# A change to a kernel

A Trainium2 kernel in raw Bass. Each change is traced through the code before it is run; then its result is given, and at the end why.

## The inputs

From the reference program:

~~~python
D_MODEL = 1024
BATCH = 1
SEQ = 512
DEPTH = 1
D_A = D_MODEL
K_A = 3
D_B = D_MODEL
K_B = 31
N_MEM = 256
N_HEADS = 4
HEAD_DIM = D_MODEL // N_HEADS
D_ATT = N_HEADS * HEAD_DIM
N_BRANCH = 3
D_FF = 2816
K_F = 3
EPS = 1e-6
IN_SPLITS = (3 * D_A, 3 * D_A + 2 * D_B, 3 * D_A + 2 * D_B + D_ATT)
D_IN = 3 * D_A + 2 * D_B + D_ATT + N_BRANCH * D_MODEL
N_MIXERS = 4
NEG = -1e30
BIG = 1e30
T5_BUCKETS = 32
T5_MAX_DIST = 128
ATTN_HEADS = 16
HEAD_DIM_2 = D_MODEL // ATTN_HEADS
KV_HEADS = 4
GQA = ATTN_HEADS // KV_HEADS
Q_BLOCK = 128
SWA_WINDOW = 128
RWKV_HEAD = 64
RWKV_HEADS = D_MODEL // RWKV_HEAD
RWKV_LORA_W = 64
RWKV_LORA_A = 64
RWKV_GN_EPS = 64e-5
NSA_CMP_LEN = 32
NSA_CMP_STRIDE = 16
NSA_CMP_HIDDEN = 128
NSA_SEL_LEN = 64
NSA_TOPK = 16
NSA_WINDOW = 512
NSA_SEL_QCHUNK = 64
LRU_WIDTH = 1280
LRU_BLOCKS = 16
LRU_BLOCK = LRU_WIDTH // LRU_BLOCKS
LRU_C = 8.0
CONV_WIDTH = 4
_drawn_inputs = setup_inputs
def setup_inputs(seed=0):
    out = dict(first_inputs(seed))
    for name, value in second_inputs(seed + 1).items():
        if name != "x":
            out[name + "_2"] = value
    return out
def setup_inputs(seed=0):
    import zlib
    import numpy as np
    out = dict(_drawn_inputs(seed))
    spreads = {}
    factors = {'norm_mix_g': 2.859,
     'norm_mem_g': 8.0,
     'b_gate': 8.0,
     'conv_b_bias': 4.177,
     'ln_b_g': 7.733,
     'ln_b_b': 8.0,
     'norm_ffn_g': 4.333,
     'norm_final_g': 2.913,
     'norm_g_2': 5.023,
     'a_sinks_2': 33.825}
    for name, (base, spread) in spreads.items():
        noise = np.random.default_rng([zlib.crc32(name.encode()), seed]).standard_normal(out[name].shape)
        drawn = base * np.exp(spread * noise) if base else spread * noise
        out[name] = __import__('jax').numpy.asarray(drawn.astype(out[name].dtype))
    for name, factor in factors.items():
        out[name] = (out[name] * factor).astype(out[name].dtype)
    return out
~~~

## The kernel

This version passes the check below. Parts that the changes do not touch are left out, as marked.

~~~python
from contextlib import ExitStack
import concourse.bass as bass
from concourse import mybir
F32 = mybir.dt.float32
F32R = mybir.dt.float32r
ALU = mybir.AluOpType
ACT = mybir.ActivationFunctionType
AX_X = mybir.AxisListType.X
P = 128
SEQ = 512
D = 1024
KT = D // P
MEM = 256
# ... lines 14 to 17 left out
EPS = 1e-6
NEG = -1e30
UNIT = KT * P
SLOTS = 4
# ... lines 22 to 31 left out
R_QKV = 47
R_Z = 50
# ... lines 34 to 39 stand in the diff
CONV_ENDS = 3
LN_MEAN = 4
LN_CENTRE = {5: (0, 1), 6: (2, 3), 7: (4, 5), 8: (6, 7)}
LN_TOTAL = 9
LN_ROOT = 10
LN_TILES = {11: (0, 1), 12: (2, 3), 13: (4, 5), 14: (6, 7)}
PARAMS = {}
# ... lines 47 to 52 left out
N_PARAMS = _at
N_MEM, N_X, N_LN, N_FFN, N_FINAL, N_LAST = range(6)
def build(nc, weights, x, mem, params, consts, table, onehot, out):
    with ExitStack() as ctx:
        base = 16512
        top = [0]
        def sb(name, shape, dt, kb=None):
            n = 4
            for v in shape[1:]:
                n *= v
            if kb is None:
                at = TEMPS + top[0]
                top[0] += (n + 31) // 32 * 32
            else:
                at = int(kb * 1024)
            return nc.alloc_sbuf_tensor_at(name, shape, dt, offset=base + at)
        TEMPS = 185 * 1024
        def sem(name):
            return ctx.enter_context(nc.semaphore(name))
# ... lines 72 to 74 left out
        h_high = sb("h_high", [P, KT, SEQ], F32R, 48)
        h_low = sb("h_low", [P, KT, SEQ], F32R, 64)
        long_u = sb("long_u", [P, KT, SEQ + 1], F32, 80)
        x_in = sb("x_in", [P, KT, SEQ], F32, 97)
# ... lines 79 to 96 left out
        x2 = sb("x2", [P, KT, SEQ], F32, 48)
        bias = sb("bias", [P, HEADS_B, 2 * P], F32, 64)
        y_res = sb("y_res", [P, KT, SEQ], F32, 80)
# ... lines 100 to 108 left out
        x3 = sb("x3", [P, KT, SEQ], F32, 129)
        result = sb("result", [P, KT, SEQ], F32, 153)
        probs = sb("probs", [P, 4, 2 * P], F32, 177)
        probs_t = sb("probs_t", [P, 2, SEQ], F32, 181)
        sw_probs = [probs, sb("sw_probs1", [P, 4, 2 * P], F32, 169)]
        sw_probs_t = [probs_t, sb("sw_probs_t1", [P, 2, SEQ], F32, 173)]
        par = sb("par", [P, N_PARAMS], F32)
        ones_sb = sb("ones_sb", [P, P], F32)
        ident_sb = sb("ident_sb", [P, P], F32, 96.25)
        gate = sb("gate", [P, 2, SEQ], F32)
        conv_acc = sb("conv_acc", [P, SEQ], F32)
        conv_sum = sb("conv_sum", [P, SEQ], F32)
# ... lines 121 to 129 stand in the diff
        short_t = gate[:, 1, :]
# ... lines 131 to 137 stand in the diff
        onehot_sb = sb("onehot_sb", [32, 3 * P], F32, 68)
        neg_sb = sb("neg_sb", [HEADS_B, 3 * P], F32, 70)
        ones, ident = ones_sb[:, :], ident_sb[:, :]
        def col(name, j):
            return par[:, bass.ds(j + PARAMS[name], 1)]
        acc = ctx.enter_context(nc.psum_tensor("acc", [P, SLOTS, SEQ], F32))
        side = ctx.enter_context(nc.psum_tensor("side", [P, 4, SEQ], F32))
# ... lines 145 to 154 left out
        par_landed = sem("par_landed")
# ... lines 156 to 158 left out
        sum_cleared = sem("sum_cleared")
# ... lines 160 to 165 stand in the diff
        act_low = sem("act_low")
# ... lines 167 to 205 left out
        gained_squared = sem("gained_squared")
# ... lines 207 to 212 stand in the diff
        sw_step = sem("sw_step")
# ... lines 214 to 218 left out
        sw_turned = sem("sw_turned")
# ... lines 220 to 230 left out
        def at_least(eng, s, n):
            if not isinstance(n, int) or n > 0:
                eng.wait_ge(s, n)
# ... lines 234 to 236 left out
        def take_window(act, it):
            p, n = it // 4, it % 4
            act.wait_ge(sw_pv, 2 * it + 2)
            act.activation(o2[:, 4 * p:4 * p + 4, n * P:(n + 1) * P],
                           acc[:, 2 + it % 2, :].rearrange("p (r c) -> p r c", r=4), ACT.Copy).then_inc(sw_out, 1)
        block = ctx.enter_context(nc.Block())
        @block.sync
        def _(sp):
# ... lines 245 to 248 left out
            for i in range(2):
                sp.dma_start(x_in[:, 4 * i:4 * i + 4, :], x[:, 4 * i:4 * i + 4, :]).then_inc(x_landed[i], 16)
# ... lines 251 to 254 left out
            for j in range(KT):
                sp.wait_ge(result_ready, j + 1)
                sp.dma_start(out[:, j, :], result[:, j, :]).then_inc(stored, 16)
# ... lines 258 to 266 stand in the diff
            pool.dma_start(x1[:, :, :], x).then_inc(x_again, 16)
# ... lines 268 to 281 left out
        def _(act):
# ... lines 283 to 290 left out
            def squares(norm, k, src, width, *waits):
                n = KT * norm + k
                for w in waits:
# ... lines 294 to 302 stand in the diff
                    act.activation(high[:, k, :], part[:, k % 2, 0:width], ACT.Copy).then_inc(act_high, 1)
            def gate_of(m, half, bias_col=None):
                act.wait_ge(unit_done, 4 * m + (2 * half + 1))
                at_least(act, taken[2 * half + 1], m)
                act.activation(gate[:, half, :], acc[:, 2 * half, :], ACT.Sigmoid,
                               bias=0.0 if bias_col is None else bias_col).then_inc(taken[2 * half], 1)
# ... lines 309 to 319 stand in the diff
                    ahead(m, s)
                    if m == 0:
                        for k in (2 * s, 2 * s + 1):
                            squares(N_X, k, x_in[:, k, :], SEQ, (x_landed[k // 4], 16))
                    if m < 2:
                        act.wait_ge(unit_done, 4 * m + s + 1)
                        act.activation(k_mem[:, 4 * m + s, :], acc[:, s, 0:MEM], ACT.Copy).then_inc(taken[s], 1)
                    elif s % 2 == 1:
                        act.wait_ge(unit_done, 4 * m + s + 1)
                        at = 4 * P * (m - 2) + 2 * P * (s // 2)
                        for t in range(2):
# ... lines 331 to 339 stand in the diff
                    if s % 2 == 1:
                        gate_of(m, s // 2)
            with act.Fori(R_Q, R_SHORT) as m:
                for s in range(SLOTS):
                    ahead(m, s)
                    act.wait_ge(unit_done, 4 * m + (s + 1))
                    act.activation(q[:, 4 * m + (s - 4 * R_Q), :], acc[:, s, :], ACT.Copy,
                                   scale=1.0 / 16).then_inc(taken[s], 1)
            def attend(head, stage):
                if stage == 1:
                    act.wait_ge(scores_done, head + 1)
                    act.wait_ge(row_max, head + 1)
                    for t in range(4):
                        act.activation(probs[:, t, :], side[:, t // 2, MEM * (t % 2):MEM * (t % 2) + MEM], ACT.Exp,
                                       bias=small[:, 0, t:t + 1], accum_out=small[:, 1, t:t + 1])\
                           .then_inc(exp_done, 1)
                if stage == 3:
                    act.wait_ge(probs_turned, head + 1)
                    at_least(act, pv_done, head)
                    act.activation(probs_t[:, 0, :], side[:, 2, :], ACT.Copy).then_inc(turned_act, 1)
                if stage == 5:
                    act.wait_ge(pv_done, head + 1)
                    for d in range(2):
                        act.activation(o_high[:, 2 * head + d, :], side[:, d, :], ACT.Copy)\
                           .then_inc(o_high_done, 1)
            def short_body(i):
# ... lines 366 to 371 stand in the diff
                        if tile == 0:
                            act.wait_ge(taken[1], R_SHORT)
                        act.activation(short_c, acc[:, s, :], ACT.Copy).then_inc(taken[s], 1)
                    if what == 2:
# ... lines 376 to 382 stand in the diff
                for s in range(SLOTS):
                    ahead(m, s)
                    if s % 2 == 1:
                        gate_of(m, s // 2, col("gate_b", 2 * m + (s // 2 - 2 * first + KT * branch)))
# ... lines 387 to 395 left out
            def ln_work(m, s):
                i = 4 * (m - R_MIX_C) + s
                if i in LN_CENTRE:
# ... lines 399 to 405 stand in the diff
                                   scale=col("ln_g", k)).then_inc(ln_silu, 1)
                    act.wait_ge(ln_silu, k + 1)
                    act.activation(yb_high[:, k, :], part[:, k % 2, :], ACT.Copy).then_inc(ln_high, 1)
# ... lines 409 to 412 left out
            def residual_round(m, first, norm, src):
                for s in range(SLOTS):
# ... lines 415 to 417 left out
                    at_least(act, square_added, n + (KT * norm - 1))
# ... lines 419 to 425 stand in the diff
                    ahead(m, s)
# ... lines 427 to 430 left out
                    at_least(act, ffn_mul, 2 * m + (half - 2 * R_UP - 1))
                    act.activation(ffn_y[s], acc[:, s, :], ACT.Copy, scale=col("ffn_w", w)).then_inc(ffn_first, 1)
                    if s % 2 == 1:
# ... lines 434 to 436 left out
                        act.activation(f_high[:, j, :], part[:, half, :], ACT.Copy).then_inc(ffn_high, 1)
# ... lines 438 to 440 left out
            def down_body(i):
                for e in range(12):
                    m, s, n = 3 * i + (R_DOWN + e // 4), e % 4, 4 * i + e // 3
                    ahead(m, s)
                    if e % 3 == 2:
                        act.wait_ge(taken[e // 3], i + (R_DOWN + 1))
                        at_least(act, square_added, n + (KT * N_FINAL - 1))
                        act.activation(square[:, e // 3 % 2, :], x2[:, n, :], ACT.Square).then_inc(squared, 1)
                        at_least(act, gained_added, n - 1)
                        act.activation(gate[:, e // 3 % 2, :], x2[:, n, :], ACT.Square, scale=col("g_final", n))\
                           .then_inc(gained_squared, 1)
# ... lines 452 to 459 stand in the diff
                    ahead(m, s)
                    act.wait_ge(unit_done, 4 * m + s + 1)
                    act.activation(q2[:, 4 * (m - R_QKV) + s, :], acc[:, s, :], ACT.Copy, scale=1.0 / 8)\
                       .then_inc(taken[s], 1)
            m = R_QKV + 2
            for s in range(SLOTS):
# ... lines 466 to 469 left out
                if s < 2:
                    act.activation(k2[:, s, :], acc[:, s, :], ACT.Copy).then_inc(taken[s], 1)
                else:
                    for t in range(2):
                        act.activation(v2[:, 2 * t:2 * t + 2, :],
                                       acc[:, 2 + t, :].rearrange("p (a c) -> p a c", a=2), ACT.Copy)\
                           .then_inc(taken[2 + t], 1)
            for m in range(R_Z, R_LAST):
                for s in range(SLOTS):
                    ahead(m, s)
                    act.wait_ge(unit_done, 4 * m + s + 1)
# ... lines 481 to 503 stand in the diff
                    act.activation(o2_high[:, k, :], part[:, k % 2, :], ACT.Copy).then_inc(gated_high, 1)
            take_window(act, KT - 1)
            for k in range(4, KT):
                act.wait_ge(gated, k + 1)
# ... lines 508 to 514 stand in the diff
                        used=None, ready=None):
                bank = s if bank is None else bank
                pe.wait_ge(weight_low, 4 * m + (s + 1))
                if first:
                    at_least(pe, taken[bank], uses(m) if used is None else used)
                for b, k in enumerate(blocks):
                    if ready:
                        pe.wait_ge(ready[0], ready[1] + k + 1)
                    for w, v in ((w_high, 0), (w_high, 1), (w_low, 0)):
                        mm = pe.matmul(acc[:, bank, 0:width], w[:, s, b * P:(b + 1) * P], moving[v][:, k, :],
                                       start=first and b == 0 and w is w_high and v == 0,
                                       stop=last and b == len(blocks) - 1 and w is w_low)
                mm.then_inc(unit_done, 1)
            def two(m, s, moving, ready, width=SEQ):
# ... lines 529 to 531 left out
                for k in range(KT):
                    pe.wait_ge(ready[0], ready[1] + k + 1)
                    for i in range(2):
                        for w, v in ((w_high, 0), (w_high, 1), (w_low, 0)):
                            mm = pe.matmul(acc[:, s + i, 0:width], w[:, s + i, k * P:(k + 1) * P],
                                           moving[v][:, k, :], start=k == 0 and w is w_high and v == 0,
                                           stop=k == KT - 1 and w is w_low)
                        if k == KT - 1:
                            mm.then_inc(unit_done, 1)
            def rows(m, s, still, tiles):
# ... lines 542 to 545 left out
                for t in range(tiles):
                    at = 2 * P * (t % half)
                    for k in range(KT):
                        for v, w in ((0, w_high), (0, w_low), (1, w_high)):
                            mm = pe.matmul(acc[:, s + t // half, at:at + 2 * P], still[v][:, k, t * P:(t + 1) * P],
                                           w[:, s:s + 2, k * P:(k + 1) * P], start=k == 0 and v == 0 and w is w_high,
                                           stop=k == KT - 1 and v == 1)
# ... lines 553 to 570 stand in the diff
            pe.wait_ge(act_low, 2 * KT)
# ... lines 572 to 574 left out
            def attend(head, stage):
                if stage == 0:
                    for s in range(SLOTS):
                        pe.wait_ge(taken[s], R_SHORT)
                    at_least(pe, o_low_done, 2 * head)
                    for t in range(4):
                        for d in range(2):
                            mm = pe.matmul(side[:, t // 2, MEM * (t % 2):MEM * (t % 2) + MEM],
                                           q[:, 2 * head + d, t * P:(t + 1) * P], k_mem[:, 2 * head + d, :],
                                           start=d == 0, stop=d == 1)
                    mm.then_inc(scores_done, 1)
                if stage == 2:
                    pe.wait_ge(probs_ready, 4 * head + 4)
                    at_least(pe, turned_act, head)
                    at_least(pe, turned_dve, head)
                    for t in range(4):
                        for b in range(2):
                            mm = pe.transpose(side[:, 2 + b, t * P:(t + 1) * P], probs[:, t, b * P:(b + 1) * P],
                                              ident)
                    mm.then_inc(probs_turned, 1)
                if stage == 4:
                    pe.wait_ge(turned_act, head + 1)
                    pe.wait_ge(turned_dve, head + 1)
                    for d in range(2):
                        for b in range(2):
                            mm = pe.matmul(side[:, d, :], v_mem[:, b, (2 * head + d) * P:(2 * head + d + 1) * P],
                                           probs_t[:, b, :], start=b == 0, stop=b == 1)
                    mm.then_inc(pv_done, 1)
# ... lines 603 to 614 left out
            for m in range(R_MIX_C, R_MIX_B):
                for s in range(SLOTS):
                    product(m, s, h if s % 2 == 0 else (o_high, o_low))
                    i = 4 * (m - R_MIX_C) + s
                    if i == LN_MEAN:
                        pe.wait_ge(conv_step, 32 * KT)
# ... lines 621 to 626 stand in the diff
            product(R_MIX_B, 3, (yb_high, yb_low))
# ... lines 628 to 631 left out
                product(R_OUT, s, (m_high, m_low))
# ... lines 633 to 638 stand in the diff
            with pe.Fori(R_UP + 1, R_DOWN) as m:
# ... lines 640 to 651 left out
            pe.matmul(side[0:HEADS_B, 2, 0:3 * P], table_sb[:, :], onehot_sb[:, :], start=True, stop=True)\
              .then_inc(strip_done, 1)
# ... lines 654 to 662 stand in the diff
                product(R_QKV + 1, s, xn)
# ... lines 664 to 672 left out
            def scores(step):
                g, p, at, n, blocks = window_of(step)
                at_least(pe, sw_step, 6 * (step - 2) + 4)
                for r in range(4):
                    mm = pe.matmul(side[:, 2 * (step % 2) + r // 2, MEM * (r % 2) + P * blocks[0]:MEM * (r % 2) + MEM],
                                   q2[at:at + 64, 4 * p + r, n * P:(n + 1) * P],
                                   k2[at:at + 64, p, (n - 1 + blocks[0]) * P:(n + 1) * P], start=True, stop=True)
                mm.then_inc(sw_scores, 1)
            def turn(step):
                blocks = window_of(step)[4]
                pe.wait_ge(sw_ready, step + 1)
                at_least(pe, sw_turned_act, step)
# ... lines 685 to 691 stand in the diff
                g, p, at, n, blocks = window_of(step)
                pe.wait_ge(sw_turned_act, step + 1)
                at_least(pe, sw_turned_dve, older(step + 1))
                at_least(pe, sw_out, step // 2 - 1)
                for b in blocks:
                    mm = pe.matmul(acc[at:at + 64, 2 + step // 2 % 2, :], v2[:, n - 1 + b, g * 64:(g + 1) * 64],
                                   sw_probs_t[step % 2][:, b, :], start=b == blocks[0], stop=b == 1)
# ... lines 699 to 712 stand in the diff
            for s in range(2, SLOTS):
                product(R_LAST, s, (o2_high, o2_low))
# ... lines 715 to 720 stand in the diff
                if isinstance(m, int) and m >= ROUNDS:
# ... lines 722 to 727 left out
            def clear_sum(n):
                dve.memset(sum_sq[:, :], 0.0).then_inc(sum_cleared, 1)
            def add_square(norm, k, slot, width=SEQ):
                n = k + KT * norm
                dve.wait_ge(squared, n + 1)
                at_least(dve, square_added, n)
                dve.wait_ge(sum_cleared, norm + 1)
# ... lines 735 to 748 stand in the diff
                dve.tensor_tensor(low[:, k, :], part[:, k % 2, 0:width], high[:, k, :].bitcast(F32), ALU.subtract)\
                   .then_inc(act_low, 1)
            def scale_all(norm, first, src, gain, high, low, width):
                dve.wait_ge(rstd_ready, norm + 1)
                for k in range(KT):
                    at_least(dve, act_low, first + k - 1)
# ... lines 755 to 759 left out
            def conv(tile, ops):
                for n in ops:
# ... lines 762 to 768 left out
                    if n == 0:
                        at_least(dve, conv_step, 32 * tile)
                        dve.tensor_scalar(conv_acc[:, :], long_u[:, tile, 0:SEQ], w, col("long_b", tile),
                                          ALU.mult, ALU.add).then_inc(conv_step, 1)
                    elif shift:
                        dve.wait_ge(conv_step, 32 * tile + n)
                        dve.scalar_tensor_tensor(conv_acc[:, shift:SEQ], long_u[:, tile, 1:SEQ + 1 - shift], w,
                                                 conv_acc[:, shift:SEQ], ALU.mult, ALU.add).then_inc(conv_step, 1)
                    else:
                        dve.wait_ge(conv_step, 32 * tile + n)
                        dve.scalar_tensor_tensor(long_u[:, tile, 1:SEQ + 1], long_u[:, tile, 1:SEQ + 1], w,
                                                 conv_acc[:, :], ALU.mult, ALU.add).then_inc(conv_step, 1)
            dve.memset(sum_sq[:, :], 0.0).then_inc(sum_cleared, 1)
            for k in range(KT):
                add_square(N_MEM, k, k % 2, MEM)
            dve.wait_ge(par_landed, 48)
# ... lines 785 to 788 left out
            for m in range(R_KV, R_LONG):
                for s in range(SLOTS):
                    ahead(m, s)
                    if m == 0:
                        add_square(N_X, 2 * s, 0)
# ... lines 794 to 803 stand in the diff
                    if s % 2 == 1:
# ... lines 805 to 807 left out
                        dve.tensor_tensor(long_u[:, 2 * m + (half - 2 * R_LONG), 1:SEQ + 1], acc[:, s, :],
                                          gate[:, half, :], ALU.mult).then_inc(taken[s], 1)
# ... lines 810 to 821 left out
            def attend(head, stage):
                if stage == 1:
                    dve.wait_ge(scores_done, head + 1)
                    dve.tensor_reduce(small[:, 0, :], side[:, 0:2, :].rearrange("p a (b c) -> p (a b) c", b=2),
                                      AX_X, ALU.max, negate=True).then_inc(row_max, 1)
                if stage == 2:
                    dve.wait_ge(exp_done, 4 * head + 4)
                    dve.reciprocal(small[:, 2, :], small[:, 1, :]).then_inc(recip_rows, 1)
                    dve.wait_ge(recip_rows, head + 1)
                    for t in range(4):
                        dve.tensor_scalar(probs[:, t, :], probs[:, t, :], small[:, 2, t:t + 1], None, ALU.mult)\
                           .then_inc(probs_ready, 1)
                if stage == 3:
                    dve.wait_ge(probs_turned, head + 1)
                    at_least(dve, pv_done, head)
                    dve.tensor_copy(probs_t[:, 1, :], side[:, 3, :]).then_inc(turned_dve, 1)
                if stage == 5:
                    dve.wait_ge(pv_done, head + 1)
                    for d in range(2):
                        dve.wait_ge(o_high_done, 2 * head + (d + 1))
                        dve.tensor_tensor(o_low[:, 2 * head + d, :], side[:, d, :],
                                          o_high[:, 2 * head + d, :].bitcast(F32), ALU.subtract)\
                           .then_inc(o_low_done, 1)
            def short_body(i):
                for e in range(12):
# ... lines 847 to 852 stand in the diff
                        dve.wait_ge(unit_done, 4 * m + (s + 1))
                        at_least(dve, short_step, n)
                        dve.tensor_tensor(short_t, acc[:, s, :], short_c, ALU.mult).then_inc(short_step, 1)
                        dve.wait_ge(short_step, n + 1)
                        dve.tensor_scalar(short_y, short_t, col("short_w", 3 * tile + 2), None, ALU.mult)\
# ... lines 858 to 864 left out
                    if what == 2:
                        dve.wait_ge(unit_done, 4 * m + (s + 1))
                        dve.wait_ge(taken[(s - 1) % 4], m + (1 if s else 0))
                        at_least(dve, short_low, tile - 1)
                        dve.tensor_tensor(part[:, t % 2, :], acc[:, s, :], short_y, ALU.mult).then_inc(short_step, 1)
                        dve.wait_ge(short_step, n + 4)
                        dve.memset(small[:, 5, 0:1], 0.0).then_inc(taken[s], 1)
# ... lines 872 to 878 stand in the diff
            def mix_round(m, first, kind, extra=None):
                for s in range(SLOTS):
                    ahead(m, s)
                    if s % 2 == 1:
# ... lines 883 to 889 left out
                        else:
# ... lines 891 to 896 left out
                            dve.memset(small[:, 5, 0:1], 0.0).then_inc(taken[s], 1)
# ... lines 898 to 903 left out
            def ln_work(m, s):
# ... lines 905 to 908 left out
                if i == LN_MEAN:
                    dve.wait_ge(mean_done, 1)
                    dve.tensor_scalar(mean[:, :], side[:, 2, :], 1.0 / D, None, ALU.mult).then_inc(mean_read, 1)
                    dve.wait_ge(mean_read, 1)
                if i in LN_CENTRE:
                    for k in LN_CENTRE[i]:
                        dve.tensor_tensor(long_u[:, k, 1:SEQ + 1], long_u[:, k, 1:SEQ + 1], mean[:, :],
                                          ALU.subtract).then_inc(centred, 1)
                    for k in LN_CENTRE[i]:
# ... lines 918 to 927 stand in the diff
                    dve.tensor_tensor(yb_low[:, k, :], part[:, k % 2, :], yb_high[:, k, :].bitcast(F32),
# ... lines 929 to 940 left out
            def residual_round(m, first, norm, dst, src):
                for s in range(SLOTS):
# ... lines 943 to 945 left out
                    dve.tensor_tensor(dst[:, n, :], acc[:, s, :], src[:, n, :], ALU.add).then_inc(taken[s], 1)
# ... lines 947 to 951 left out
            def up_round(m):
                for s in range(SLOTS):
# ... lines 954 to 959 left out
                    dve.scalar_tensor_tensor(y[:, 1:SEQ], acc[:, s, 0:SEQ - 1], col("ffn_w", w + 1), y[:, 1:SEQ],
                                             ALU.mult, ALU.add).then_inc(ffn_step, 1)
                    dve.wait_ge(ffn_step, 4 * m + (s + 1 - 4 * R_UP))
                    dve.scalar_tensor_tensor(y[:, 2:SEQ], acc[:, s, 0:SEQ - 2], col("ffn_w", w), y[:, 2:SEQ],
                                             ALU.mult, ALU.add).then_inc(taken[s], 1)
                    if s % 2 == 1:
# ... lines 966 to 968 left out
                        dve.tensor_tensor(part[:, half, :], ffn_y[s - 1], y, ALU.mult).then_inc(ffn_mul, 1)
# ... lines 970 to 989 left out
            dve.memset(sum_gained[:, :], 0.0).then_inc(gained_cleared, 1)
            dve.wait_ge(gained_cleared, 1)
            g_final = par[:, PARAMS["g_final"]:PARAMS["g_final"] + KT]
            g_second = par[:, PARAMS["g_second"]:PARAMS["g_second"] + KT]
            dve.tensor_tensor(gain2[:, :], g_final, g_second, ALU.mult).then_inc(gain2_done, 1)
            down_body(0)
            dve.wait_ge(strip_done, 1)
# ... lines 997 to 1035 stand in the diff
                                             bias[:, 4 * g + r, lo:], 1.0, NEG, ALU.add, ALU.max,
                                             sm[:, 3, r:r + 1]).then_inc(sw_step, 1)
                dve.wait_ge(sw_step, 6 * step + 4)
                sink = par[:, PARAMS["sinks"] + 4 * g:PARAMS["sinks"] + 4 * g + 4]
                dve.tensor_tensor(sm[:, 5, :], sm[:, 3, :], sink, ALU.max).then_inc(sw_step, 1)
                dve.wait_ge(sw_step, 6 * step + 5)
                dve.tensor_scalar(sm[:, 0, :], sm[:, 5, :], -1.0, None, ALU.mult).then_inc(sw_minus, 1)
# ... lines 1043 to 1049 stand in the diff
                dve.reciprocal(sm[:, 4, :], sm[:, 4, :]).then_inc(sw_recip, 1)
                dve.wait_ge(sw_recip, step + 1)
                dve.tensor_tensor(pr[:, :, lo:], pr[:, :, lo:],
                                  sm[:, 4, :].unsqueeze(2).broadcast_to((P, 4, 2 * P - lo)), ALU.mult)\
                   .then_inc(sw_ready, 1)
            def gate_tile(k):
                dve.wait_ge(sw_out, 4 * (k // 4) + 4)
                at_least(dve, gated_low, k - 1)
                dve.tensor_tensor(part[:, k % 2, :], o2[:, k, :], z[:, k, :], ALU.mult).then_inc(gated, 1)
            def gated_low_of(k):
                dve.wait_ge(gated_high, k + 1)
                dve.tensor_tensor(o2_low[:, k, :], part[:, k % 2, :], o2_high[:, k, :].bitcast(F32), ALU.subtract)\
                   .then_inc(gated_low, 1)
# ... lines 1063 to 1068 stand in the diff
                if step % 8 >= 2:
                    dve.wait_ge(sw_turned, step + 1)
                    at_least(dve, sw_pv, step - 1)
                    dve.tensor_copy(sw_probs_t[step % 2][:, 0, :], acc[:, 0, :]).then_inc(sw_turned_dve, 1)
                if step + 1 < 2 * KT:
                    normalised(step + 1)
                if step - 1 in GATE_EARLY:
# ... lines 1076 to 1083 stand in the diff
                    gated_low_of(k - 1)
            gated_low_of(KT - 1)
            for m in range(R_LAST, ROUNDS):
                residual_round(m, R_LAST, N_LAST, x3, y_res)
# ... lines 1088 to 1094 stand in the diff
    exact, buckets, far = 16, 32, 128
# ... lines 1096 to 1105 left out
def kernel(**inputs):
# ... lines 1107 to 1141 left out
    params = np.concatenate([
# ... lines 1143 to 1164 left out
~~~

## The check

Each version is built for the chip and then run in the instruction-level simulator with its race detector on. The run must end, and the outputs must be finite and agree with the reference within bounds. A version can fail by a data race, a semaphore race, a deadlock, NaN or inf, wrong values, a read of memory that it has not written, or a refusal by the build. The simulator fills memory that was never written with NaN and refuses most reads of bytes that still belong to an earlier tile. The race detector takes semaphore waits and drains, with what follows from them, as order. Queue order serves between TensorE's matmuls and transposes, except in the row-tile case below; on another engine it does not order a compute instruction's write after an earlier compute instruction's read, whatever the distance. It also counts as data races, when nothing orders them, two engines on one PSUM bank and 32-partition quadrant, reads included; two matmuls from different row tiles of one tiling mode into one bank and quadrant; and two Pool instructions in which different Q7 cores both read or both write the same 16 partitions, the cores being counted from each operand's start partition. A wait on an engine's compute instruction covers its earlier compute instructions. Most reads of SBUF or PSUM bytes last written under another tensor's name are refused, padding included.

## Change 1, to the kernel above

~~~diff
--- before.py
+++ after.py
@@ -34,6 +34,7 @@
 R_LAST = 52
 ROUNDS = 54
 DOWN_SKIPS = 4
+X_TILES = (6, 7, 9, 10, 11, 13, 14, 15)
 CONV_Q = 6
 CONV_SHORT = 108
 CONV_A = 5
@@ -121,9 +122,11 @@
         part = sb("part", [P, 2, SEQ], F32)
         square = sb("square", [P, 2, SEQ], F32)
         sum_sq = sb("sum_sq", [P, SEQ], F32)
-        rstd = sb("rstd", [P, SEQ], F32)
+        stat_col = sb("stat_col", [P, 8], F32)
+        root_col = sb("root_col", [P, 8], F32)
         small = sb("small", [P, 6, 4], F32)
-        sw_small = [small, sb("sw_small1", [P, 6, 4], F32)]
+        sw_small = [small, sb("sw_small1", [P, 6, 4], F32), sb("sw_small2", [P, 6, 4], F32)]
+        sw_probs.append(gate.rearrange("p a (b c) -> p (a b) c", b=2))
         gain2 = sb("gain2", [P, KT], F32)
         assert TEMPS + top[0] + base <= 229344, TEMPS + top[0] + base - 229344
         short_c = gate[:, 0, :]
@@ -131,7 +134,6 @@
         short_y = square[:, 0, :]
         mean = conv_sum
         sum_gained = conv_sum
-        rstd2 = conv_acc
         ffn_y = [gate[:, 0, :], gate[:, 1, :], conv_acc[:, :], conv_sum[:, :]]
         strip = sb("strip", [HEADS_B, 3 * P], F32, 64)
         table_sb = sb("table_sb", [32, HEADS_B], F32, 66)
@@ -160,6 +162,7 @@
         stat_done = sem("stat_done")
         stat_read = sem("stat_read")
         recip_done = sem("recip_done")
+        root_done = sem("root_done")
         rstd_ready = sem("rstd_ready")
         scaled = sem("scaled")
         act_high = sem("act_high")
@@ -207,6 +210,7 @@
         gained_added = sem("gained_added")
         gained_stat = sem("gained_stat")
         second_step = sem("second_step")
+        root2_done = sem("root2_done")
         rstd2_ready = sem("rstd2_ready")
         y_ready = sem("y_ready")
         sw_scores = sem("sw_scores")
@@ -258,9 +262,6 @@
             sp.wait_ge(stored, 16 * KT)
         @block.gpsimd
         def _(pool):
-            pool.dma_start(par[:, :], params).then_inc(par_landed, 16)
-            pool.dma_start(ones, consts[:, 0:P]).then_inc(par_landed, 16)
-            pool.dma_start(ident, consts[:, P:2 * P]).then_inc(par_landed, 16)
             pool.memset(long_u[:, :, 0:1], 0.0).then_inc(pads_set, 1)
             pool.memset(conv_sum[:, :], 0.0).then_inc(pads_set, 1)
             pool.wait_ge(ln_low, KT)
@@ -294,9 +295,9 @@
                     act.wait_ge(*w)
                 at_least(act, square_added, n - 1)
                 act.activation(square[:, k % 2, 0:width], src, ACT.Square).then_inc(squared, 1)
-            def root(norm, width):
+            def root(norm, n=SEQ // P):
                 act.wait_ge(recip_done, norm + 1)
-                act.activation(rstd[:, 0:width], rstd[:, 0:width], ACT.Sqrt).then_inc(rstd_ready, 1)
+                act.activation(root_col[:, 0:n], stat_col[:, 0:n], ACT.Sqrt).then_inc(root_done, 1)
             def high_tiles(first, high, width):
                 for k in range(KT):
                     act.wait_ge(scaled, first + k + 1)
@@ -309,11 +310,14 @@
             def x_high(k):
                 act.wait_ge(scaled, KT + k + 1)
                 act.activation(h_high[:, k, :], part[:, k % 2, :], ACT.Copy).then_inc(act_high, 1)
+            act.dma_start(ones, consts[:, 0:P]).then_inc(par_landed, 16)
+            act.dma_start(ident, consts[:, P:2 * P]).then_inc(par_landed, 16)
+            act.dma_start(par[:, :], params).then_inc(par_landed, 16)
             for k in range(KT):
                 squares(N_MEM, k, mem_in[:, k, :], MEM, (mem_landed[k // 4], 16))
             round_high(0, 0)
             round_high(0, 1)
-            root(N_MEM, MEM)
+            root(N_MEM, MEM // P)
             high_tiles(0, mem_high, MEM)
             for m in range(R_KV, R_LONG):
                 for s in range(SLOTS):
@@ -331,9 +335,9 @@
                             act.activation(v_mem[:, t, at:at + 2 * P], acc[:, s - 1 + t, 0:2 * P], ACT.Copy)\
                                .then_inc(taken[s - 1 + t], 1)
                     if m == 1 and s == 0:
-                        root(N_X, SEQ)
-                    if m in (1, 2):
-                        x_high(4 * (m - 1) + s)
+                        root(N_X)
+                    if 4 * m + s in X_TILES:
+                        x_high(X_TILES.index(4 * m + s))
             with act.Fori(R_LONG, R_Q) as m:
                 for s in range(SLOTS):
                     ahead(m, s)
@@ -366,6 +370,7 @@
                 for e in range(12):
                     m, s, tile, what = 3 * i + (R_SHORT + e // 4), e % 4, 4 * i + e // 3, e % 3
                     ahead(m, s)
+                    attend(2 * i + e // 6, e % 6)
                     if what == 0:
                         act.wait_ge(unit_done, 4 * m + (s + 1))
                         at_least(act, short_step, 4 * tile - 3)
@@ -376,7 +381,6 @@
                         act.wait_ge(short_step, 4 * tile + 4)
                         act.activation(ya_high[:, tile, :], part[:, e // 3 % 2, :], ACT.Copy)\
                            .then_inc(short_high, 1)
-                    attend(2 * i + e // 6, e % 6)
             for i in range(2):
                 short_body(i)
             def mix_round(m, first, branch, extra=None):
@@ -399,7 +403,7 @@
                     for k in LN_CENTRE[i]:
                         squares(N_LN, k, long_u[:, k, 1:SEQ + 1], SEQ, (centred, k + 1))
                 if i == LN_ROOT:
-                    root(N_LN, SEQ)
+                    root(N_LN)
                 for k in LN_TILES.get(i, ()):
                     act.wait_ge(ln_scaled, k + 1)
                     act.activation(part[:, k % 2, :], part[:, k % 2, :], ACT.Silu, bias=col("ln_b", k),
@@ -419,7 +423,7 @@
                     act.activation(square[:, s % 2, :], src[:, n, :], ACT.Square).then_inc(squared, 1)
             with act.Fori(R_OUT, R_UP) as m:
                 residual_round(m, R_OUT, N_FFN, x1)
-            root(N_FFN, SEQ)
+            root(N_FFN)
             high_tiles(2 * KT, h_high, SEQ)
             def up_round(m):
                 for s in range(SLOTS):
@@ -452,8 +456,8 @@
             for i in range(2):
                 down_body(i)
             act.wait_ge(second_step, 2)
-            act.activation(rstd2[:, :], rstd2[:, :], ACT.Sqrt, scale=float(D)).then_inc(rstd2_ready, 1)
-            root(N_FINAL, SEQ)
+            act.activation(root_col[:, 4:8], stat_col[:, 4:8], ACT.Sqrt, scale=float(D)).then_inc(root2_done, 1)
+            root(N_FINAL)
             high_tiles(3 * KT, xn_high, SEQ)
             for m in range(R_QKV, R_QKV + 2):
                 for s in range(SLOTS):
@@ -481,23 +485,23 @@
                     act.activation(z[:, 4 * (m - R_Z) + s, :], acc[:, s, :], ACT.Silu).then_inc(taken[s], 1)
             def exps(step):
                 lo = 0 if step % 8 >= 2 else P
-                pr, sm = sw_probs[step % 2], sw_small[step % 2]
+                pr, sm = sw_probs[step % 3], sw_small[step % 3]
                 act.wait_ge(sw_minus, step + 1)
                 act.wait_ge(sw_step, 6 * step + 6)
                 for r in range(4):
                     act.activation(pr[:, r, lo:], pr[:, r, lo:], ACT.Exp, bias=sm[:, 0, r:r + 1],
                                    accum_out=sm[:, 1, r:r + 1]).then_inc(sw_exp, 1)
                 act.activation(sm[:, 2, :], sm[:, 2, :], ACT.Exp).then_inc(sw_exp, 1)
-            exps(0)
-            exps(1)
+            for step in range(3):
+                exps(step)
             for step in range(2 * KT):
                 act.wait_ge(sw_turned, step + 1)
                 at_least(act, sw_pv, step - 1)
                 act.activation(sw_probs_t[step % 2][:, 1, :], acc[:, 1, :], ACT.Copy).then_inc(sw_turned_act, 1)
                 if step % 2 == 1 and step > 1:
                     take_window(act, step // 2 - 1)
-                if step + 2 < 2 * KT:
-                    exps(step + 2)
+                if step + 3 < 2 * KT:
+                    exps(step + 3)
                 if step in GATE_EARLY:
                     k = GATE_EARLY[step]
                     act.wait_ge(gated, k + 1)
@@ -508,7 +512,7 @@
                 act.activation(o2_high[:, k, :], part[:, k % 2, :], ACT.Copy).then_inc(gated_high, 1)
             for m in range(R_LAST, ROUNDS):
                 residual_round(m, R_LAST, N_LAST, x3)
-            root(N_LAST, SEQ)
+            root(N_LAST)
         @block.tensor
         def _(pe):
             def product(m, s, moving, width=SEQ, blocks=range(KT), bank=None, first=True, last=True,
@@ -553,18 +557,29 @@
                 mm.then_inc(unit_done, 2)
             def total(norm, width):
                 pe.wait_ge(square_added, KT * (norm + 1))
-                pe.matmul(side[:, 3, 0:width], ones, sum_sq[:, 0:width], start=True, stop=True)\
-                  .then_inc(stat_done, 1)
+                for t in range(width // P):
+                    mm = pe.matmul(side[:, 3, t:t + 1], sum_sq[:, t * P:(t + 1) * P], ones[:, 0:1],
+                                   start=True, stop=True)
+                mm.then_inc(stat_done, 1)
+            def spread(norm, width):
+                pe.wait_ge(root_done, norm + 1)
+                for t in range(width // P):
+                    mm = pe.matmul(side[:, 3, t * P:(t + 1) * P], root_col[:, t:t + 1].broadcast_to((P, P)), ident,
+                                   start=True, stop=True)
+                mm.then_inc(rstd_ready, 1)
             h = (h_high, h_low)
             memory = (mem_high, mem_low)
             pe.wait_ge(par_landed, 48)
             total(N_MEM, MEM)
+            spread(N_MEM, MEM)
             two(0, 0, memory, (act_low, 0), MEM)
             for s in range(2, SLOTS):
                 product(0, s, memory, MEM)
             total(N_X, SEQ)
             for s in range(SLOTS):
                 product(1, s, memory, MEM)
+                if s == 1:
+                    spread(N_X, SEQ)
             for m in range(R_KV + 2, R_LONG):
                 for s in (0, 2):
                     rows(m, s, memory, 2)
@@ -621,6 +636,8 @@
                         pe.matmul(side[:, 2, :], ones, conv_sum[:, :], start=True, stop=True).then_inc(mean_done, 1)
                     if i == LN_TOTAL:
                         total(N_LN, SEQ)
+                    if i == LN_ROOT:
+                        spread(N_LN, SEQ)
             product(R_MIX_B, 0, h)
             product(R_MIX_B, 1, (yb_high, yb_low), ready=(ln_low, 0))
             product(R_MIX_B, 2, h)
@@ -633,6 +650,7 @@
             for s in range(SLOTS):
                 product(R_OUT + 1, s, (m_high, m_low))
             total(N_FFN, SEQ)
+            spread(N_FFN, SEQ)
             two(R_UP, 0, h, (act_low, 2 * KT))
             for s in range(2, SLOTS):
                 product(R_UP, s, h)
@@ -654,9 +672,18 @@
             down_body(1)
             total(N_FINAL, SEQ)
             pe.wait_ge(gained_added, KT)
-            pe.matmul(side[:, 2, :], ones, sum_gained[:, :], start=True, stop=True).then_inc(gained_stat, 1)
+            for t in range(SEQ // P):
+                mm = pe.matmul(side[:, 2, t:t + 1], sum_gained[:, t * P:(t + 1) * P], ones[:, 0:1],
+                               start=True, stop=True)
+            mm.then_inc(gained_stat, 1)
+            pe.wait_ge(root2_done, 1)
+            for t in range(SEQ // P):
+                mm = pe.matmul(side[:, 2, t * P:(t + 1) * P], root_col[:, 4 + t:5 + t].broadcast_to((P, P)), ident,
+                               start=True, stop=True)
+            mm.then_inc(rstd2_ready, 1)
             xn = (xn_high, xn_low)
             two(R_QKV, 0, xn, (act_low, 3 * KT))
+            spread(N_FINAL, SEQ)
             for s in range(2, SLOTS):
                 product(R_QKV, s, xn)
             for s in range(SLOTS):
@@ -685,7 +712,7 @@
                 at_least(pe, sw_turned_dve, older(step))
                 for b in blocks:
                     for r in range(4):
-                        mm = pe.transpose(acc[:, b, r * P:(r + 1) * P], sw_probs[step % 2][:, r, b * P:(b + 1) * P],
+                        mm = pe.transpose(acc[:, b, r * P:(r + 1) * P], sw_probs[step % 3][:, r, b * P:(b + 1) * P],
                                           ident)
                 mm.then_inc(sw_turned, 1)
             def outputs(step):
@@ -699,14 +726,14 @@
                 mm.then_inc(sw_pv, 1)
             for s in range(SLOTS):
                 pe.wait_ge(taken[s], uses(R_Z))
-            scores(0)
-            scores(1)
+            for step in range(3):
+                scores(step)
             for s in range(SLOTS):
                 pe.wait_ge(taken[s], uses(R_LAST))
             for step in range(2 * KT):
                 turn(step)
-                if step + 2 < 2 * KT:
-                    scores(step + 2)
+                if step + 3 < 2 * KT:
+                    scores(step + 3)
                 outputs(step)
             pe.wait_ge(sw_out, KT)
             two(R_LAST, 0, (o2_high, o2_low), (gated_low, 0))
@@ -715,6 +742,7 @@
             for s in range(SLOTS):
                 product(R_LAST + 1, s, (o2_high, o2_low))
             total(N_LAST, SEQ)
+            spread(N_LAST, SEQ)
         @block.vector
         def _(dve):
             def take_low(m, s):
@@ -735,14 +763,15 @@
                 dve.tensor_tensor(sum_sq[:, 0:width], sum_sq[:, 0:width], square[:, slot, 0:width], ALU.add)\
                    .then_inc(square_added, 1)
             def mean_square(norm, width):
+                n = width // P
                 dve.wait_ge(stat_done, norm + 1)
-                dve.tensor_scalar(rstd[:, 0:width], side[:, 3, 0:width], 1.0 / D, EPS, ALU.mult, ALU.add)\
+                dve.tensor_scalar(stat_col[:, 0:n], side[:, 3, 0:n], 1.0 / D, EPS, ALU.mult, ALU.add)\
                    .then_inc(stat_read, 1)
                 dve.wait_ge(stat_read, norm + 1)
-                dve.reciprocal(rstd[:, 0:width], rstd[:, 0:width]).then_inc(recip_done, 1)
+                dve.reciprocal(stat_col[:, 0:n], stat_col[:, 0:n]).then_inc(recip_done, 1)
                 clear_sum(norm + 1)
             def scale_tile(first, k, src, gain, width):
-                dve.scalar_tensor_tensor(part[:, k % 2, 0:width], src, col(gain, k), rstd[:, 0:width],
+                dve.scalar_tensor_tensor(part[:, k % 2, 0:width], src, col(gain, k), side[:, 3, 0:width],
                                          ALU.mult, ALU.mult).then_inc(scaled, 1)
             def low_tile(first, k, high, low, width):
                 dve.wait_ge(act_high, first + k + 1)
@@ -794,10 +823,11 @@
                         add_square(N_X, 2 * s + 1, 1)
                     if m == 1 and s == 0:
                         mean_square(N_X, SEQ)
+                    if 4 * m + s in X_TILES:
+                        k = X_TILES.index(4 * m + s)
                         dve.wait_ge(rstd_ready, N_X + 1)
-                    if m in (1, 2):
-                        scale_tile(KT, 4 * (m - 1) + s, x_in[:, 4 * (m - 1) + s, :], "g_mix", SEQ)
-                        low_tile(KT, 4 * (m - 1) + s, h_high, h_low, SEQ)
+                        scale_tile(KT, k, x_in[:, k, :], "g_mix", SEQ)
+                        low_tile(KT, k, h_high, h_low, SEQ)
             with dve.Fori(R_LONG, R_Q) as m:
                 for s in range(SLOTS):
                     ahead(m, s)
@@ -847,6 +877,7 @@
                     m, s, t, what = 3 * i + (R_SHORT + e // 4), e % 4, e // 3, e % 3
                     tile = 4 * i + t
                     ahead(m, s)
+                    attend(2 * i + e // 6, e % 6)
                     n = 4 * tile
                     if what == 1:
                         dve.wait_ge(taken[(s - 1) % 4], m + (1 if s else 0))
@@ -872,7 +903,6 @@
                         dve.wait_ge(short_high, tile + 1)
                         dve.tensor_tensor(ya_low[:, tile, :], part[:, t % 2, :], ya_high[:, tile, :].bitcast(F32),
                                           ALU.subtract).then_inc(short_low, 1)
-                    attend(2 * i + e // 6, e % 6)
                     conv_by(8 * CONV_Q + (12 * i + e + 1) * CONV_SHORT // 24)
             for i in range(2):
                 short_body(i)
@@ -918,10 +948,11 @@
                         add_square(N_LN, k, k % 2)
                 if i == LN_ROOT:
                     mean_square(N_LN, SEQ)
+                if i == LN_ROOT + 1:
                     dve.wait_ge(rstd_ready, N_LN + 1)
                 for k in LN_TILES.get(i, ()):
                     at_least(dve, ln_low, k - 1)
-                    dve.tensor_tensor(part[:, k % 2, :], long_u[:, k, 1:SEQ + 1], rstd[:, :], ALU.mult)\
+                    dve.tensor_tensor(part[:, k % 2, :], long_u[:, k, 1:SEQ + 1], side[:, 3, :], ALU.mult)\
                        .then_inc(ln_scaled, 1)
                 for k in LN_TILES.get(i, ()):
                     dve.wait_ge(ln_high, k + 1)
@@ -997,39 +1028,44 @@
             dve.tensor_tensor(strip[:, :], side[0:HEADS_B, 2, 0:3 * P], neg_sb[:, :], ALU.add).then_inc(strip_ready, 1)
             down_body(1)
             dve.wait_ge(stat_done, N_FINAL + 1)
-            dve.tensor_scalar(rstd[:, :], side[:, 3, :], 1.0 / D, EPS, ALU.mult, ALU.add).then_inc(stat_read, 1)
+            dve.tensor_scalar(stat_col[:, 0:4], side[:, 3, 0:4], 1.0 / D, EPS, ALU.mult, ALU.add)\
+               .then_inc(stat_read, 1)
             dve.wait_ge(stat_read, N_FINAL + 1)
             dve.wait_ge(gained_stat, 1)
-            dve.scalar_tensor_tensor(rstd2[:, :], rstd[:, :], EPS * D, side[:, 2, :], ALU.mult, ALU.add)\
-               .then_inc(second_step, 1)
+            dve.scalar_tensor_tensor(stat_col[:, 4:8], stat_col[:, 0:4], EPS * D, side[:, 2, 0:4],
+                                     ALU.mult, ALU.add).then_inc(second_step, 1)
             dve.wait_ge(second_step, 1)
-            dve.reciprocal(rstd2[:, :], rstd2[:, :]).then_inc(second_step, 1)
-            dve.reciprocal(rstd[:, :], rstd[:, :]).then_inc(recip_done, 1)
+            dve.reciprocal(stat_col[:, 4:8], stat_col[:, 4:8]).then_inc(second_step, 1)
+            dve.reciprocal(stat_col[:, 0:4], stat_col[:, 0:4]).then_inc(recip_done, 1)
             clear_sum(N_FINAL + 1)
             dve.wait_ge(gain2_done, 1)
             dve.wait_ge(rstd2_ready, 1)
             for k in range(KT):
                 at_least(dve, act_low, 3 * KT + k - 1)
-                dve.scalar_tensor_tensor(part[:, k % 2, :], x2[:, k, :], gain2[:, k:k + 1], rstd2[:, :],
+                dve.scalar_tensor_tensor(part[:, k % 2, :], x2[:, k, :], gain2[:, k:k + 1], side[:, 2, :],
                                          ALU.mult, ALU.mult).then_inc(scaled, 1)
                 if k:
                     low_tile(3 * KT, k - 1, xn_high, xn_low, SEQ)
             low_tile(3 * KT, KT - 1, xn_high, xn_low, SEQ)
-            dve.wait_ge(rstd_ready, N_FINAL + 1)
             for m in range(R_QKV, R_LAST):
                 for s in range(SLOTS):
                     ahead(m, s)
                     k = 4 * (m - R_QKV) + s
-                    if k < KT:
-                        dve.scalar_tensor_tensor(y_res[:, k, :], x2[:, k, :], col("g_final", k), rstd[:, :],
+                    if k == 0:
+                        continue
+                    if k == 1:
+                        dve.wait_ge(rstd_ready, N_FINAL + 1)
+                    if k <= KT:
+                        k -= 1
+                        dve.scalar_tensor_tensor(y_res[:, k, :], x2[:, k, :], col("g_final", k), side[:, 3, :],
                                                  ALU.mult, ALU.mult).then_inc(y_ready, 1)
             dve.wait_ge(bias_landed, 16)
             def biased(step):
                 g, n = 2 * (step // 8) + step % 2, step % 8 // 2
                 lo = 0 if n else P
-                pr, sm = sw_probs[step % 2], sw_small[step % 2]
+                pr, sm = sw_probs[step % 3], sw_small[step % 3]
                 dve.wait_ge(sw_scores, step + 1)
-                at_least(dve, sw_turned, step - 1)
+                at_least(dve, sw_turned, step - 2)
                 for r in range(4):
                     at = MEM * (r % 2)
                     dve.tensor_tensor_reduce(pr[:, r, lo:], side[:, 2 * (step % 2) + r // 2, at + lo:at + MEM],
@@ -1043,7 +1079,7 @@
                 dve.tensor_tensor(sm[:, 2, :], sink, sm[:, 5, :], ALU.subtract).then_inc(sw_step, 1)
             def normalised(step):
                 lo = 0 if step % 8 >= 2 else P
-                pr, sm = sw_probs[step % 2], sw_small[step % 2]
+                pr, sm = sw_probs[step % 3], sw_small[step % 3]
                 dve.wait_ge(sw_exp, 5 * step + 5)
                 dve.tensor_tensor(sm[:, 4, :], sm[:, 1, :], sm[:, 2, :], ALU.add).then_inc(sw_sum, 1)
                 dve.wait_ge(sw_sum, step + 1)
@@ -1063,6 +1099,7 @@
             biased(0)
             biased(1)
             normalised(0)
+            biased(2)
             for s in range(SLOTS):
                 dve.wait_ge(taken[s], uses(R_LAST))
             for step in range(2 * KT):
@@ -1076,8 +1113,8 @@
                     gated_low_of(GATE_EARLY[step - 1])
                 if step in GATE_EARLY:
                     gate_tile(GATE_EARLY[step])
-                if step + 2 < 2 * KT:
-                    biased(step + 2)
+                if step + 3 < 2 * KT:
+                    biased(step + 3)
             for k in range(4, KT):
                 gate_tile(k)
                 if k > 4:
@@ -1088,7 +1125,7 @@
             mean_square(N_LAST, SEQ)
             dve.wait_ge(rstd_ready, N_LAST + 1)
             for k in range(KT):
-                dve.scalar_tensor_tensor(result[:, k, :], x3[:, k, :], col("g_last", k), rstd[:, :],
+                dve.scalar_tensor_tensor(result[:, k, :], x3[:, k, :], col("g_last", k), side[:, 3, :],
                                          ALU.mult, ALU.mult).then_inc(result_ready, 1)
 def distance_columns():
     import numpy as np
~~~

### Trace

1. Hunks in order.
- Constants: `X_TILES` = 6, 7, 9, 10, 11, 13, 14, 15.
- SBUF: `rstd` goes, `stat_col`, `root_col` and `sw_small2` come. A third `sw_probs` is a view of `gate`. The `rstd2` alias goes.
- Semaphores `root_done`, `root2_done` are new.
- Parameter, ones and ident DMAs move from Pool to ACT.
- `root` works on columns.
- X tiles move to other slots.
- `attend` goes ahead of the short work on ACT and DVE.
- PE: `total` gives columns in `side` bank 3, and the new `spread` broadcasts roots into bank 3 (bank 2 for the second norm).
- DVE reads `side` instead of `rstd`. The `y_res` work shifts one slot later.
- Window attention goes from depth 2 to depth 3.

2. Arithmetic. `matmul(side[:, 3, t:t + 1], sum_sq[:, t*P:(t+1)*P], ones[:, 0:1])` gives partition p the column sum of sum_sq for position t*128+p. `spread` has stationary `root_col[:, t:t + 1].broadcast_to((P, P))` and moving `ident`, so out[m, n] = sum over k of root[k]·I[k, n] = root[n], for every m. That is the row broadcast the old form had. Each 1- or 128-column write is its own start/stop group, so the bank-wide clearing of bits that the Trainium skill's PSUM page describes harms nothing: no group accumulates later. For the second norm, the columns 4:8 follow the same formula with scale D.

3. Operands. The scale instructions take one SBUF tensor and one PSUM tensor. `stat_col[:, 4:8]` is formed from SBUF `stat_col` and PSUM `side[:, 2, 0:4]`. The PSUM page allows one PSUM tensor input, which holds throughout. Added bytes are 32 + 32 + 96 against 2048 removed, so space shrinks.

4. Norm chain, reuse of small buffers. Does ACT overwrite `root_col` while PE reads it? For N_X, `root` waits `recip_done` 2. DVE gives it after passing `rstd_ready` 1 in `scale_all`, which PE gave on its last spread matmul. The read is closed. `stat_col` rewritten by DVE likewise follows rstd_ready, hence root_done, hence ACT's read.

5. Bank 3, N_MEM to N_X. `total(N_X)` writes bank 3. DVE's last bank-3 scale precedes the last act_low of memory, and `two(0, 0, memory, (act_low, 0), MEM)` waits act_low 8 first. The next possible conflict is `spread(N_X)` against DVE's stat read: PE waits root_done 2, behind recip_done 2 and stat_read 2.

6. Deadlock at N_X. PE issues product(1,0), product(1,1), then waits root_done 2. ACT at (1,0) copies after unit_done 5, then runs root. DVE at (1,0) needs stat_done 2, issued before round 1. DVE waits rstd_ready 2 only at index 6 = (1,2); its (1,0) and (1,1) work needs nothing past product(1,1). Weights for (1,2) come from `ahead` at (1,0). The chain moves.

7. X tiles. Index 6 gives k=0, index 10 gives k=3, index 15 gives k=7; ACT and DVE use the same index. `part[:, k % 2]` written at k+2 follows DVE's low read at k: ACT's wait on `scaled` for k+1 covers low k, and DVE waits `act_high` for k+1. The PE has `pe.wait_ge(act_low, 2 * KT)` after the K/V rounds and before attention writes banks 2 and 3. x_in is now read until (3,3); its neighbours in lines 79 to 96 are left out, so an overlap with v_mem cannot be tested.

8. LN. total comes at i=9 and spread at i=10, after product. ACT root and DVE mean_square run at i=10, and DVE waits at i=11. PE's product i=10 precedes the spread, and DVE's `ahead` is not starved. Bank-3 reads end with tile 7; `product(R_MIX_B, 1, ..., ready=(ln_low, 0))` waits for all eight before N_FFN's total.

9. N_FFN. `two(R_UP, 0, h, (act_low, 2 * KT))` waits to act_low 24, past every scale read.

10. N_FINAL. PE writes bank 2 columns, waits root2_done (ACT waited second_step 2, so DVE's bank-2 read is over), and spreads. `two(R_QKV...)` needs act_low 32; of the two spreads DVE needs only the one that gives rstd2_ready for that. `spread(N_FINAL)` follows. DVE skips k=0 and waits rstd_ready 5 at (47,1), whose `ahead` needs at most units both given by `two`. No cycle. stat_col[0:4] is inverted after second_step 1, so the earlier reader is finished.

11. Does scores(1), writing banks 2 and 3, hit a DVE `y_res` read of bank 3? The last read is k=8 turned 7, at (49,0). `taken` at uses(R_LAST) is awaited straight after scores, so the R_Z products stand before them on PE. These wait `weight_low` up to (51,3), which with one weight slot per s DVE gives no earlier than (50,3). That covers (49,0).
x2[:, 7] is read one slot later than before; whether k2 or another buffer lies there, and who waits `y_ready`, is in left-out lines.

12. Moved `attend`. ACT stage 1 at e=1 needs PE stage 0 and DVE row_max. DVE reaches row_max before its own e=1 work. Stage 3 needs PE stage 2, which needs probs_ready of DVE's e=2. Stage 5 needs PE stage 4; a product at e=4 needs `taken` from e=0. All requirements point at earlier indices or at the same attend stage. PE's own order, lines 603 to 614, is left out, but either placement is satisfied.

13. Depth 3, first trips. scores(2) waits sw_step 4 (biased(0)); scores(3) waits 10. DVE: biased 0, 1, normalised 0 (sw_exp 5), biased 2 (sw_scores 3). ACT runs exps 0, 1, 2. PE turn(0) waits sw_ready 1. At loop step 0 DVE does normalised(1), biased(3), waiting sw_turned 1: step 0's buffer is free exactly then. Middle, step 7: scores(10) waits 6·8+4=52, biased(8), done at DVE step 5. End: step 12 issues 15; normalised(15) at step 14 has exps(15) from ACT step 12. No cycle.

14. Buffers at depth 3. `sm` of step 3: ACT read column 0 before sw_exp 5, which DVE awaited. ACT's accum into `sm[:, 1]` waits sw_step 24, issued after normalised(0). Banks stay `step % 2`, guarded by sw_step.
`gate` as third probs: last users are the gained squares and their DVE adds, behind gained_stat. Step 2 has lo=0 and writes all 256 columns; step 8 has lo=128 and only block 1 is turned. The name is still `gate`. The rearrange is called on the tensor itself; a and b have strides 512 and 256, so they merge.

15. DMAs on ACT. Three increments of 16 and waits of 48 by PE and DVE. ACT's first `col` use follows DVE and PE work that waited 48. Pool keeps its memsets.

16. N_LAST: total waits square_added 48, spread waits root_done 6, and result reads bank 3 afterwards with no later PE write.

17. Weighing. No fault found. The riskiest new access is the late `y_res` read of bank 3 against scores(1), closed by `pe.wait_ge(weight_low, 4 * m + (s + 1))` in the R_Z products. Residual doubt is on hidden SBUF overlaps with x_in and x2. The forecast is a pass.

Verdict before the run: it passes the check (chance of passing: 82 in 100).

### Result

The version passed the check.

## Why change 1 passed

A near version read memory that it had not written, or went out of bounds:

~~~text
RuntimeError: Attempt to read data for sbuf tensor stat_col_104 (id: 61) accessed memory that's partially uninitialized
~~~

From that version to this one:

~~~diff
--- before.py
+++ after.py
@@ -296,7 +296,7 @@
                 at_least(act, square_added, n - 1)
                 act.activation(square[:, k % 2, 0:width], src, ACT.Square).then_inc(squared, 1)
-            def root(norm):
+            def root(norm, n=SEQ // P):
                 act.wait_ge(recip_done, norm + 1)
-                act.activation(root_col[:, 0:4], stat_col[:, 0:4], ACT.Sqrt).then_inc(root_done, 1)
+                act.activation(root_col[:, 0:n], stat_col[:, 0:n], ACT.Sqrt).then_inc(root_done, 1)
             def high_tiles(first, high, width):
                 for k in range(KT):
@@ -318,5 +318,5 @@
             round_high(0, 0)
             round_high(0, 1)
-            root(N_MEM)
+            root(N_MEM, MEM // P)
             high_tiles(0, mem_high, MEM)
             for m in range(R_KV, R_LONG):
~~~

For the memory norm only 256 positions exist, so only 2 of the 4 statistic columns are written before the first root. `total(N_MEM, MEM)` runs `for t in range(width // P)`, 256 / 128 = 2 matmuls, and `mean_square`, whose `n = width // P`, writes `stat_col[:, 0:n]`, here `stat_col[:, 0:2]`. That call for N_MEM stands in left-out lines, but the message fits this width.

The near version's root took no width and read `stat_col[:, 0:4]` for every norm. At N_MEM, columns 2 and 3 had never been written by anything. The simulator therefore refused the read as "partially uninitialized", naming `stat_col`. The message does not print the instruction, but the two versions differ only in the width of the ACT square root, so that is the reader.

The passing version reads and writes `[:, 0:n]` and calls `root(N_MEM, MEM // P)`, so n = 2. `spread(N_MEM, MEM)` then reads just `root_col` columns 0 and 1. The five later norms cover 512 positions and 4 columns, and the default `n=SEQ // P` fits them. Columns 4:8 are written by `second_step` 1 and inverted by `second_step` 2 before their root.

The deciding rule is the check's: most reads of memory never written are refused, and this activation's read of `stat_col` is one of them. The spare roots would feed nothing, since the spread takes 2 columns; a chip run was not run.

The trace in hindsight. The forecast was right. Steps 2 and 4 decided the statistic path, with step 5 for bank 3, but none compared the columns written for N_MEM (2) with those read by `root` (2), the place where the near version broke. The trace recorded that `root` works on columns and never asked how many. Step 11 rested on the left-out body of `ahead` and the weight hand-over, step 12 on the left-out PE placement of `attend`; steps 7 and 11 left overlaps of `x_in` and `x2` open. The pass settles those doubts for the simulator only.

To carry over. When full-width statistics become a few columns in one shared buffer, compare for each norm the columns written with the columns read, starting with the narrowest norm that runs first.
